# A change to a kernel

A Trainium2 kernel in Tile. Each change is traced through the code before it is run; then its result is given, and at the end why.

## The inputs

From the reference program:

~~~python
D_MODEL = 1024
BATCH = 1
SEQ = 2048
DEPTH = 1
DEC_BATCH = 1
DEC_SEQ = 32
PAST_LEN = 128
CHUNK = 64
HEAD_DIM = 64
N_HEADS_A = 4
N_HEADS_B = 8
WIDTH_A = N_HEADS_A * 2 * HEAD_DIM
WIDTH_B = N_HEADS_B * HEAD_DIM
MIX_WIDTH = WIDTH_A + WIDTH_B
IN_COLS = 3 * WIDTH_A + 3 * WIDTH_B
D_FF = 4 * D_MODEL
D_PLE = 256
N_BUCKETS = 32
MAX_DISTANCE = 128
BAND_CHUNKS = 8
WINDOW_B = BAND_CHUNKS * CHUNK
BAND_LEN = WINDOW_B + CHUNK
REL_CLIP = 128
Q_BLOCK = 128
EPS = 1e-6
SUBLN_EPS = 1e-5
NEG = -1e30
kernel_name = "hymba_diff_band_stream_step"
_drawn_inputs = setup_inputs
def setup_inputs(seed: int = 0) -> dict:
    key = jax.random.key(seed)
    ks = jax.random.split(key, 32)
    f32 = jnp.float32
    nrm = lambda k, shape, s: jax.random.normal(k, shape, f32) * s
    cache_b_len = min(WINDOW_B, PAST_LEN)
    return {
        "x_prompt": nrm(ks[0], (BATCH, SEQ, D_MODEL), 1.0),
        "x_sample": nrm(ks[1], (DEC_BATCH, DEC_SEQ, D_MODEL), 1.0),
        "cache_a_k": nrm(ks[2], (DEPTH, DEC_BATCH, PAST_LEN, N_HEADS_A, 2, HEAD_DIM), 1.0),
        "cache_a_v": nrm(ks[3], (DEPTH, DEC_BATCH, PAST_LEN, N_HEADS_A, 2 * HEAD_DIM), 1.0),
        "cache_b_k": nrm(ks[4], (DEPTH, DEC_BATCH, cache_b_len, N_HEADS_B, HEAD_DIM), 1.0),
        "cache_b_v": nrm(ks[5], (DEPTH, DEC_BATCH, cache_b_len, N_HEADS_B, HEAD_DIM), 1.0),
        "p_prompt": nrm(ks[6], (DEPTH, BATCH, SEQ, D_PLE), 1.0),
        "p_sample": nrm(ks[7], (DEPTH, DEC_BATCH, DEC_SEQ, D_PLE), 1.0),
        "t5_table": nrm(ks[8], (N_BUCKETS, N_HEADS_A), 0.5),
        "g_attn": 1.0 + nrm(ks[9], (DEPTH, D_MODEL), 0.02),
        "w_in": nrm(ks[10], (DEPTH, D_MODEL, IN_COLS), D_MODEL ** -0.5),
        "lambda_q1": nrm(ks[11], (DEPTH, HEAD_DIM), 0.1),
        "lambda_k1": nrm(ks[12], (DEPTH, HEAD_DIM), 0.1),
        "lambda_q2": nrm(ks[13], (DEPTH, HEAD_DIM), 0.1),
        "lambda_k2": nrm(ks[14], (DEPTH, HEAD_DIM), 0.1),
        "subln_g": 1.0 + nrm(ks[15], (DEPTH, 2 * HEAD_DIM), 0.02),
        "band_table": nrm(ks[16], (DEPTH, 2 * REL_CLIP + 1, N_HEADS_B), 0.5),
        "out_norm_b": 1.0 + nrm(ks[17], (DEPTH, WIDTH_B), 0.02),
        "w_out": nrm(ks[18], (DEPTH, MIX_WIDTH, D_MODEL), MIX_WIDTH ** -0.5),
        "g_mlp": 1.0 + nrm(ks[19], (DEPTH, D_MODEL), 0.02),
        "w_up": nrm(ks[20], (DEPTH, D_MODEL, D_FF), D_MODEL ** -0.5),
        "w_down": nrm(ks[21], (DEPTH, D_FF, D_MODEL), D_FF ** -0.5),
        "w_ple_gate": nrm(ks[22], (DEPTH, D_MODEL, D_MODEL), D_MODEL ** -0.5),
        "w_ple_proj": nrm(ks[23], (DEPTH, D_PLE, D_MODEL), D_PLE ** -0.5),
        "g_final": 1.0 + nrm(ks[24], (D_MODEL,), 0.02),
    }
def setup_inputs(seed=0):
    import zlib
    import numpy as np
    out = dict(_drawn_inputs(seed))
    spreads = {}
    factors = {'lambda_k2': 3.428,
     'subln_g': 6.488,
     'out_norm_b': 5.487,
     'g_mlp': 3.777,
     'g_final': 2.847}
    for name, (base, spread) in spreads.items():
        noise = np.random.default_rng([zlib.crc32(name.encode()), seed]).standard_normal(out[name].shape)
        drawn = base * np.exp(spread * noise) if base else spread * noise
        out[name] = __import__('jax').numpy.asarray(drawn.astype(out[name].dtype))
    for name, factor in factors.items():
        out[name] = (out[name] * factor).astype(out[name].dtype)
    return out
~~~

## The kernel

This version passes the check below. Parts that the changes do not touch are left out, as marked.

~~~python
import math
from contextlib import ExitStack
from itertools import chain, islice
import numpy as np
import concourse.bacc as bacc
import concourse.bass as bass
import concourse.tile as tile
from concourse import mybir
from concourse.bass_utils import run_bass_kernel_spmd
from concourse.masks import make_identity
F32 = mybir.dt.float32
F32R = mybir.dt.float32r
# ... lines 13 to 15 left out
PSUM = bass.MemoryType.PSUM
P = 128
D = 1024
SP = 2048
SS = 32
T = SP + SS
PAST = 128
# ... lines 23 to 25 left out
DPLE = 256
# ... lines 27 to 30 left out
BLK = 544
# ... lines 32 to 37 left out
BN = {0: 512, 1: 512, 2: 512, 3: 544}
HALVES = [(0, 1), (2, 3)]
# ... lines 40 to 59 left out
MM = 2
# ... lines 61 to 69 left out
def drain(gen):
    for _ in gen:
        pass
def weave2(main, sides, at):
    n = 0
    for _ in main:
# ... lines 76 to 79 left out
    for side in sides:
        drain(side)
def weave(main, side, step, i=0, n=1):
    for _ in main:
        if i % step == 0:
            for _ in range(n):
                next(side, None)
        i += 1
    drain(side)
class Rings:
    def __init__(self, *rings):
        self.rings, self.i = rings, 0
    def tile(self, *args, **kw):
        pool, kw["tag"] = self.rings[self.i % len(self.rings)]
        self.i += 1
        return pool.tile(*args, **kw)
# ... lines 96 to 98 left out
    def tile(self, *args, bufs=1, **kw):
        return self.pool.tile(*args, bufs=max(bufs - self.cap, 1), **kw)
class Parts:
    def __init__(self, tiles, per):
        self.tiles, self.per = tiles, per
# ... lines 104 to 106 left out
class Sized:
    def __init__(self, pool, aw, whole=False):
        self.pool, self.aw, self.whole = pool, aw, whole
    def tile(self, *args, **kw):
        return self.pool.tile(*args, **kw)
class Kern:
    def __init__(self, tc, a):
# ... lines 114 to 116 left out
        self.nt = 3
        self.pieces = None
    def dma(self, dst, src):
        if dst.dtype == F32R:
            dst = dst.bitcast(F32)
        if src.dtype == F32R:
            src = src.bitcast(F32)
        return self.nc.sync.dma_start(dst, src)
    def pool_tt(self, out, a, b, op):
        nc = self.nc
        if len(out.shape) == 2:
            n = out.shape[1]
            m = -(-n // PW)
            for i in range(m):
                sl = slice(n * i // m, n * (i + 1) // m)
                nc.gpsimd.tensor_tensor(out[:, sl], a[:, sl], b[:, sl], op=op)
            return
        k, n = out.shape[1:]
# ... lines 135 to 139 left out
        for i in range(0, k, s):
            sl = slice(i, min(i + s, k))
            nc.gpsimd.tensor_tensor(out[:, sl], a[:, sl], b[:, sl], op=op)
    def split(self, hi, lo, raw, hi_eng="act", lo_eng="pool"):
        nc = self.nc
        if hi_eng == "act":
            nc.scalar.activation(hi, raw, AF.Copy)
        else:
            nc.vector.tensor_copy(hi, raw)
        if lo_eng == "pool":
            self.pool_tt(lo, raw, hi.bitcast(F32), ALU.subtract)
        else:
            nc.vector.tensor_tensor(lo, raw, hi.bitcast(F32), op=ALU.subtract)
    def wunit(self, src, shape, hi_eng="act", lo_eng="pool", pool=None):
        nc = self.nc
        raw = self.rawp.tile([P] + shape, F32, bufs=2, name="wr")
        self.dma(raw, src)
        if self.pieces is not None:
            n = shape[0] // 2
            parts = []
            for x in range(2):
                parts.append(self.piece([n] + shape[1:]))
                self.split(*parts[x], raw[:, n * x : n * x + n], hi_eng, lo_eng)
            return tuple(Parts([p[i] for p in parts], n) for i in range(2))
        if pool is None:
            hi = self.wp.tile([P] + shape, F32R, tag="wh", bufs=3, name="wh")
            lo = self.wp.tile([P] + shape, F32R, tag="wl", bufs=3, name="wl")
        else:
            hi = pool.tile([P] + shape, F32R, tag="wh0", bufs=4, name="wh0")
            lo = pool.tile([P] + shape, F32R, tag="wl0", bufs=4, name="wl0")
        self.split(hi, lo, raw, hi_eng, lo_eng)
        return hi, lo
    def piece(self, shape):
        return [r.tile([P] + shape, F32R, name="piece") for r in self.pieces]
    def mm3(self, ps, terms, start=True, stop=True):
        nc = self.nc
        n = len(terms)
        for i, (lh, ll, rh, rl) in enumerate(terms):
            nc.tensor.matmul(ps, lh, rh, start=start and i == 0, stop=False)
            nc.tensor.matmul(ps, lh, rl, start=False, stop=False)
            nc.tensor.matmul(ps, ll, rh, start=False, stop=stop and i == n - 1)
    def rsqrt(self, pool, src, n, scale, eps, eng, tag="rs", np_=P, bufs=None, out=None, vtag=None):
        nc = self.nc
        v = pool.tile([P, n], F32, tag=vtag or tag + "v", bufs=bufs, name="rsv")[:np_]
        nc.scalar.activation(v, src, AF.Copy, scale=scale, bias=eps)
        y0 = pool.tile([P, n], F32, tag=tag + "y", bufs=bufs, name="rsy")[:np_]
        nc.scalar.activation(y0, v, AF.Ln)
        nc.scalar.activation(y0, y0, AF.Exp, scale=-0.5)
        eng.tensor_tensor(v, v, y0, op=ALU.mult)
        eng.tensor_tensor(v, v, y0, op=ALU.mult)
        eng.tensor_scalar(v, v, -0.5, 1.5, op0=ALU.mult, op1=ALU.add)
        out = y0 if out is None else out
        eng.tensor_tensor(out, y0, v, op=ALU.mult)
        return out
    def xsrc(self, t0, n):
        a = self.a
        if t0 < SP:
            return a["x_prompt"][0, t0 : t0 + n, :]
        return a["x_sample"][0, t0 - SP : t0 - SP + n, :]
    def consts(self, cp):
        nc, a = self.nc, self.a
        self.ident = cp.tile([P, P], F32, name="ident")
        make_identity(nc, self.ident)
        ones = cp.tile([P, P], F32, name="ones")
        nc.gpsimd.memset(ones, 1.0)
        self.ones = cp.tile([P, P], F32R, name="ones_r")
# ... lines 206 to 224 stand in the diff
        lv = wk.tile([P, 4, HD], F32, name="lv")
        for i, n in enumerate(("lambda_q1", "lambda_k1", "lambda_q2", "lambda_k2")):
            self.dma(lv[:, i], a[n].broadcast_to([P, HD]))
        pr = wk.tile([P, 2, HD], F32, name="lpr")
        nc.vector.tensor_tensor(pr[:, 0], lv[:, 0], lv[:, 1], op=ALU.mult)
        nc.vector.tensor_tensor(pr[:, 1], lv[:, 2], lv[:, 3], op=ALU.mult)
        s = wk.tile([P, 2], F32, name="lsum")
        nc.vector.tensor_reduce(s, pr, axis=AX.X, op=ALU.add)
        e = wk.tile([P, 2], F32, name="lexp")
        nc.scalar.activation(e, s, AF.Exp)
        self.nlam = cp.tile([P, 1], F32, name="nlam")
        nc.vector.tensor_tensor(self.nlam, e[:, 1:2], e[:, 0:1], op=ALU.subtract)
        nc.vector.tensor_scalar(self.nlam, self.nlam, -LAM_INIT, None, op0=ALU.add)
    def biases(self, wk, ps):
# ... lines 239 to 247 left out
        pa = ps.tile([P, 512], F32, tag="tp", name="pa")
# ... lines 249 to 251 left out
        nc.vector.tensor_scalar(va, va, va[:, 0:1], None, op0=ALU.subtract)
        vb = wk.tile([8, 768], F32, name="vb_row")
        for c0, n in ((0, 512), (512, 256)):
            pb = ps.tile([P, 512], F32, tag="tp", name="pb")
# ... lines 256 to 258 left out
        self.dba = self.dram([4, P * 384], F32, "dba")
        self.dbb = self.dram([8, P * 768], F32, "dbb")
        ra = self.dram([4, 384], F32, "ra")
        rb = self.dram([8, 768], F32, "rb")
        self.dma(ra, va)
        self.dma(rb, vb)
        for h in range(4):
            self.dma(
                self.dba[h].rearrange("(r c) -> r c", c=384), ra[h : h + 1].broadcast_to([P, 384])
            )
        for h in range(8):
            self.dma(
                self.dbb[h].rearrange("(r c) -> r c", c=768), rb[h : h + 1].broadcast_to([P, 768])
            )
    def dram(self, shape, dt, name):
        return self.dp.tile(shape, dt, name=name)
# ... lines 275 to 277 left out
        src = self.dba[h, 127 : 127 + P * 383].rearrange("(p c) -> p c", c=383)[:, :256]
        self.dma(t[:, 256:512], src)
        nc.gpsimd.memset(t[:, 0:256], 0.0)
        nc.gpsimd.memset(t[0:64, 448:512], NEG)
        return t
    def bias_b(self, pool, h):
        nc = self.nc
        t = pool.tile([P, 640], F32, tag="bb", bufs=2, name="bb")
        src = self.dbb[h, 127 : 127 + P * 767].rearrange("(p c) -> p c", c=767)[:, :640]
        self.dma(t, src)
        nc.gpsimd.memset(t[0:64, 576:640], NEG)
# ... lines 289 to 295 stand in the diff
        self.oT = self.dram([P, 8, T], F32, "oT")
# ... lines 297 to 303 stand in the diff
        self.rb[b] = sg.tile([P, BLK], F32, tag="rbt", bufs=3, name="rbt")
    def prep(self, b, acts, pp, mm, tag, first=None):
        nc = self.nc
        aH, aL = acts[b]
# ... lines 308 to 338 stand in the diff
                nc.tensor.transpose(rp[:, c0 % 512 : c0 % 512 + n], r.broadcast_to([n, P]), self.ident[:n, :n])
            late.append(spread)
            yield
        rp = mm.tile([P, 512], F32, tag=tag, name="rp")
        for f in late[:4]:
            f()
        nc.scalar.activation(self.rb[b][:, :512], rp, AF.Copy)
        if b == 3:
            rp = mm.tile([P, 512], F32, tag=tag, name="rp")
            late[4]()
            nc.scalar.activation(self.rb[b][:, 512 : 512 + SS], rp[:, :SS], AF.Copy)
    def ktok(self, b):
        if b < 3:
            return [(0, 512 * b, 512)]
        return [(0, 512 * b, 512), (512, SP + PAST, SS)]
    def vunits(self, grp, c, **kw):
        col = 1536 * grp + 1024 + 256 * c
        wv = self.a["w_in"][0][:, col : col + 256].rearrange("(k p) c -> p k c", p=P)
        return [self.wunit(wv[:, 4 * i : 4 * i + 4], [4, 256], **kw) for i in range(2)]
    def vtile(self, b, i, grp, c, u, acts, sg, mm):
        nc, a = self.nc, self.a
        dv = 128 if grp == 0 else 64
        vo_p, vo_s = (a["va_p"], a["va_s"]) if grp == 0 else (a["vb_p"], a["vb_s"])
        aH, aL = acts[b]
        c0, n = toks(b)[i]
        t0 = 512 * b + c0
        ps = mm.tile([P, 512], F32, tag="mm", name="vps")
        self.mm3(
            ps[:n, :256],
            [
                (aH[:, k, c0 : c0 + n], aL[:, k, c0 : c0 + n], u[k // 4][0][:, k % 4], u[k // 4][1][:, k % 4])
# ... lines 370 to 372 left out
        raw = sg.tile([P, 256], F32, tag="vraw", bufs=2, name="vraw")
        nc.scalar.activation(raw[:n], ps[:n, :256], AF.Copy, scale=self.rcol[:n, 4 * b + i : 4 * b + i + 1])
        hl = sg.tile([P, 256 // dv, 2, dv], F32R, tag="vhl", bufs=2, name="vhl")
        r3 = raw.rearrange("p (h d) -> p h d", d=dv)
        self.split(hl[:n, :, 0], hl[:n, :, 1], r3[:n], "dve", "dve")
        row = t0 if t0 < SP else t0 + PAST
        self.dma(
            self.vS[grp][row : row + n, 512 * c : 512 * c + 512],
# ... lines 381 to 388 left out
    def proj(self, half, grp, acts, sg, mm, tp, vs=range(2), gs=range(4)):
# ... lines 390 to 400 left out
        for g in gs:
            gi = 4 * grp + g
            for kind in range(2):
                col = base + 512 * kind + P * g
                wh, wl = self.wunit(W[:, col : col + P].rearrange("(k p) c -> p k c", p=P), [8, P])
                for b in half:
                    aH, aL = acts[b]
                    hi = sg.tile([P, BLK], F32R, tag="qh", bufs=2, name="qh")
                    lo = sg.tile([P, BLK], F32R, tag="ql", bufs=2, name="ql")
                    if kind == 1:
                        raw = sg.tile([P, BLK], F32, tag="kr", bufs=2, name="kr")
                    for s0, n in SUBS[b]:
                        ps = mm.tile([P, 512], F32, tag="mm", name="qps")
# ... lines 414 to 429 left out
                        else:
                            r_ = raw[:, s0 : s0 + n]
                            nc.vector.tensor_tensor(r_, ps[:, :n], rb, op=ALU.mult)
                        self.split(h_, l_, r_, "act", "pool")
                    if kind == 0:
                        for i, t in enumerate((hi, lo)):
# ... lines 436 to 439 left out
                            if b == 3:
                                self.dma(
                                    self.qS[gi, :, :, 8, i, :SS].rearrange("m r c -> (m r) c"), t[:, 512 : 512 + SS]
                                )
                        yield
                        continue
                    for i, t in enumerate((hi, lo)):
                        for c0, kc, n in self.ktok(b):
                            self.dma(self.kS[gi, i, :, kc : kc + n], t[:, c0 : c0 + n])
                    yield
                    def knat(b=b, g=g, raw=raw):
                        if grp == 0 or b == 3:
                            tps = tp.tile([P, 4, P], F32, tag="mm", name="ktp")
                            for i in range(4):
                                nc.tensor.transpose(tps[:, i], raw[:, i * P : i * P + P], self.ident)
                            kn = sg.tile([P, 4, P], F32, tag="kn", bufs=2, name="kn")
                            nc.scalar.activation(kn, tps, AF.Copy)
                            t0 = 512 * b if grp == 0 else 0
                            self.dma(
                                ko_p[t0 : t0 + 512, P * g : P * g + P].rearrange("(i p) c -> p i c", p=P), kn
                            )
                        if b == 3:
                            tps = tp.tile([P, 4, P], F32, tag="mm", name="ktp2")
                            nc.tensor.transpose(tps[:SS, 0], raw[:, 512:544], self.ident)
                            kn = sg.tile([P, 4, P], F32, tag="kn", bufs=2, name="kn2")
                            nc.scalar.activation(kn[:SS, 0], tps[:SS, 0], AF.Copy)
                            self.dma(ko_s[:, P * g : P * g + P], kn[:SS, 0])
                    if grp == 0 or b == 3:
                        late.append(knat)
        while late:
            late.pop(0)()
        yield
    def caches(self, sg, tp):
# ... lines 473 to 488 stand in the diff
                for g in range(4):
                    self.dma(
                        self.kS[4 * grp + g, i, :, SP : SP + PAST], t[:, P * g : P * g + P]
                    )
            for c in range(2):
                raw = sg.tile([P, 256], F32, tag="vraw", bufs=2, name="cvr")
                self.dma(raw, cv[:, 256 * c : 256 * c + 256])
                hl = sg.tile([P, nh // 2, 2, dv], F32R, tag="vhl", bufs=2, name="cvhl")
                r3 = raw.rearrange("p (h d) -> p h d", d=dv)
                self.split(hl[:, :, 0], hl[:, :, 1], r3, "dve", "pool")
                self.dma(
                    self.vS[grp][SP : SP + PAST, 512 * c : 512 * c + 512],
                    hl.rearrange("p a b d -> p (a b d)"),
                )
    def load_q(self, q, gi, ms, j, n=1):
        for d in range(2):
            dst = q[64 * d : 64 * d + 64]
            if j is None:
                for i, m in enumerate(ms):
                    self.dma(dst[:, i, :, :SS], self.qS[gi, m, :, 8, :, :SS])
# ... lines 509 to 517 left out
    def attn_a(self, js, pool, ps_s, ps_t, ps_o):
# ... lines 519 to 522 left out
        for g in range(4):
            ba = self.bias_a(pool, g)
            kts = [pool.tile([P, 2, 1024], F32R, tag="ka", bufs=2 if self.small else 3, name="ka") for _ in range(0, nk, 1024)]
            if last:
                ks = pool.tile([P, 2, PAST + SS], F32R, tag="ks", bufs=1, name="ks")
# ... lines 528 to 540 left out
    def attn_a_pair(self, g, j, ka, ba, pool, ps_s, ps_t, ps_o, late):
# ... lines 542 to 614 left out
        for c0 in range(0, len(kts), 4):
# ... lines 616 to 634 left out
            for qi, w in enumerate(ws):
# ... lines 636 to 639 left out
                tp = ps_t.tile([P, 4, P], F32, tag="tp", name="tpp")
# ... lines 641 to 669 left out
        nc.vector.scalar_tensor_tensor(os_, os_, self.g_sub, r, op0=ALU.mult, op1=ALU.mult)
# ... lines 671 to 722 left out
    def attn_b_pair(self, h, j, kt, v, kb, bb, q, t1, pool, ps_s, ps_t, ps_o, step, late):
# ... lines 724 to 732 left out
        for qi, t in enumerate(tiles):
# ... lines 734 to 748 left out
            def first(qi=qi, nr=nr, k0=k0, n=n, b0=b0, nb=nb, w=w, held=held):
                e = pool.tile([P, 640], F32, tag="e", bufs=4, name="eb")[:nr, :n]
                st = pool.tile([P, 5], F32, tag="st", bufs=4, name="stb")[:nr]
# ... lines 752 to 765 left out
                nc.vector.reciprocal(st[:, 2:3], st[:, 1:2])
                nc.scalar.activation(e, e, AF.Copy, scale=st[:, 2:3])
                return ins.ins
            def second(qi=qi, nr=nr, kts=kts, held=held, end=t is tiles[-1]):
# ... lines 770 to 773 left out
                for x0 in range(0, len(kts), 4):
                    ch = kts[x0 : x0 + 4]
                    tp = ps_t.tile([P, 4, P], F32, tag="tp", name="tpb")
                    for x, (i, kn) in enumerate(ch):
                        nc.tensor.transpose(
                            tp[:kn, x, :nr], e[:, P * (x0 + x) : P * (x0 + x) + kn], self.ident[:nr, :nr]
                        )
                    groups = [(0, len(ch), P)] if not samp else [(0, 1, P), (1, 1, SS)]
                    for a0, na, kn in groups:
                        sl = ch[0][0] - kfirst + a0
                        h_, l_ = (p[:kn, sl : sl + na, i, P * qi : P * qi + nr] for i in range(2))
                        s_ = tp[:kn, a0 : a0 + na, :nr]
                        nc.scalar.activation(h_, s_, AF.Copy)
                        nc.vector.tensor_tensor(l_, s_, h_.bitcast(F32), op=ALU.subtract)
# ... lines 788 to 791 left out
    def attn_b_out(self, samp, nq, spans, kfirst, kb, v, p, t1, ps_o):
        nc = self.nc
        o = ps_o.tile([P, 512], F32, tag="o", name="ob").rearrange("p (i c) -> p i c", i=2)
        if samp:
            order = [(0, P, 0, nq), (1, SS, 0, nq)]
        else:
            s0 = [i for i, _ in spans[0]]
            s1 = [i for i, _ in spans[1]]
            both = [i for i in s0 if i in s1]
            order = [(i, P, 0, 256) for i in both]
            order += [(i, P, 0, 128) for i in s0 if i not in s1]
            order += [(i, P, 128, 256) for i in s1 if i not in s0]
        for x, (i, kn, qa, qb) in enumerate(order):
            vt = v[:kn, (SP - kb) // P + i] if samp else v[:kn, i - kb // P]
            nc.tensor.matmul(
                o[:, :, qa:qb], vt, p[:kn, i - kfirst, :, qa:qb], start=x == 0, stop=x == len(order) - 1
            )
# ... lines 809 to 841 stand in the diff
        return t
    def onorm(self, b, wk, ps, tag, dst):
        nc = self.nc
        n, t0 = BN[b], 512 * b
        sq = wk.tile([P, BLK], F32, tag="acc", bufs=2, name="sqacc")[:, :n]
        for k in range(4, 8):
            raw = self.raw_o(wk, k, t0, n)
            if k == 4:
                nc.scalar.activation(sq, raw, AF.Square)
            else:
                nc.scalar.activation(raw, raw, AF.Square)
                self.pool_tt(sq, sq, raw, ALU.add)
        yield from self.colnorm2(sq, b, 1.0 / 512, wk, ps, tag, dst, [])
    def oload(self, b, wk, up, out):
        nc = self.nc
        n, t0 = BN[b], 512 * b
        if up.whole:
            oact = [up.tile([P, 8, up.aw], F32R, tag="act", name="oact") for _ in range(2)]
            oact = [[t[:, k, :n] for k in range(8)] for t in oact]
        else:
            oact = [[up.tile([P, up.aw], F32R, tag="u", name="ou")[:, :n] for k in range(8)] for _ in range(2)]
        out[b] = oact
        for k in range(8):
            if k == 4:
                r = wk.tile([P, BLK], F32, tag="r", bufs=2, name="rb")[:, :n]
                self.dma(r, self.rB[:, t0 : t0 + n])
            raw = self.raw_o(wk, k, t0, n)
            if k >= 4:
                nc.vector.scalar_tensor_tensor(
                    raw, raw, self.g_b[:, k - 4 : k - 3], r, op0=ALU.mult, op1=ALU.mult
                )
            self.split(oact[0][k], oact[1][k], raw, "act", "dve")
            yield
    def outproj(self, b, wk, oact, ps, acc):
        nc, a = self.nc, self.a
        n, t0 = BN[b], 512 * b
        W = a["w_out"][0]
        sq = wk.tile([P, BLK], F32, tag="acc", bufs=2, name="sqacc2")[:, :n]
        acc.append(sq)
        for d in range(8):
            wh, wl = self.wunit(W[:, P * d : P * d + P].rearrange("(k p) c -> p k c", p=P), [8, P])
            h = wk.tile([P, BLK], F32, tag="tmp", bufs=self.nt, name="hd")[:, :n]
            self.dma(h, self.xT[:, d, t0 : t0 + n])
            for s0, sn in SUBS[b]:
                p = ps.tile([P, 512], F32, tag="mm", name="ops")[:, :sn]
# ... lines 887 to 896 left out
            else:
                tmp = wk.tile([P, BLK], F32, tag="tmp", bufs=self.nt, name="tmp")[:, :n]
# ... lines 899 to 902 left out
    def cnorm(self, b, wk, act, out, r=None):
        nc = self.nc
        n, t0 = BN[b], 512 * b
# ... lines 906 to 911 left out
        for k in range(8):
            tmp = wk.tile([P, BLK], F32, tag="tmp", bufs=self.nt, name="tmp")[:, :n]
# ... lines 914 to 919 left out
    def cparts(self, b, wk, cs, out, r):
        nc = self.nc
        n, t0 = BN[b], 512 * b
# ... lines 923 to 926 left out
        for k in range(4):
            c = []
            for i in range(2):
                tmp = wk.tile([P, BLK], F32, tag="tmp", bufs=self.nt, name="tmp")[:, :n]
                kk = k + 4 * i
# ... lines 932 to 937 left out
            raw = {"b11": b11, "b21": b21, "b22": b22, "t3": b22, "t1": b12, "t2": b11, "t4": b21}
            def parts(*which):
# ... lines 940 to 948 left out
    def cstage(self, b, up, out, r):
        nc = self.nc
        n, t0 = BN[b], 512 * b
# ... lines 952 to 954 left out
        def parts(k, *which):
# ... lines 956 to 960 left out
        for k in range(4):
            c = []
            for i in range(2):
                tmp = up.tile([P, up.aw], F32, tag="u", name="ct")[:, :n]
                kk = k + 4 * i
# ... lines 966 to 989 left out
    def colnorm(self, *args):
        out = []
        drain(self.colnorm2(*args, out))
# ... lines 993 to 995 left out
        n, t0, subs = BN[b], 512 * b, SUBS[b]
# ... lines 997 to 1017 left out
    def mlp_up(self, ch, nf, blocks, st, wk, up, mm):
# ... lines 1019 to 1024 left out
        for f, b in order:
# ... lines 1026 to 1033 left out
            for s0, sn in SUBS[b]:
                ps = mm.tile([P, 512], F32, tag="mm", name="ups")[:, :sn]
# ... lines 1036 to 1039 left out
                r = wk.tile([P, BLK], F32, tag="tmp", bufs=self.nt, name="relu")[:, :sn]
# ... lines 1041 to 1044 left out
    def mlp_down(self, ch, nf, blocks, us, st, wk, mm):
# ... lines 1046 to 1048 left out
        for dh in range(nf):
# ... lines 1050 to 1055 left out
            for d in range(nd):
                dd = nd * dh + d
                for b in blocks:
                    h = st[b][0]
                    for s0, sn in SUBS[b]:
                        ps = mm.tile([P, 512], F32, tag="mm", name="dps")[:, :sn]
# ... lines 1062 to 1086 left out
        for _ in c:
# ... lines 1088 to 1091 left out
    def mlp7(self, b, hh, box, ops, wk, up, mm, md):
# ... lines 1093 to 1096 left out
        def downs(ch, us):
            for dh in range(2):
# ... lines 1099 to 1102 left out
                for d in range(4):
                    for s0, sn in SUBS[b]:
                        ps = md.tile([P, 512], F32, tag="mm", name="dps")[:, :sn]
# ... lines 1106 to 1121 left out
        def prod(out, more, w, x):
            ps = banks.tile([P, 512], F32, name="ups")[:, :m]
# ... lines 1124 to 1133 left out
        def tmp(name, w):
            return wk.tile([P, BLK], F32, tag="tmp", bufs=self.nt, name=name)[:, :w]
# ... lines 1136 to 1138 left out
                raws.append(self.rawp.tile([P, 4, 256], F32, bufs=2, name="wr"))
# ... lines 1140 to 1168 left out
        drain(g)
        h = hh.tile([P, 8, BLK], F32, tag="h", name="h")
# ... lines 1171 to 1173 left out
        for ch in range(DFF // (2 * P)):
            if ch > 0:
                w = {}
                drain(weights(ch, w, self.piece))
            us = []
            for f in range(2):
                us.append([up.tile([P, up.aw], F32R, tag="u", name=x)[:, :n] for x in ("uh", "ul")])
            r0, r1 = tmp("r0", n), tmp("r1", n)
            c11, c12, c21, c22 = r0[:, :m], r0[:, m:], r1[:, :m], r1[:, m:]
            t1 = prod(tmp("t1", m), None, w["a11"], "b11")
            prod(c11, t1, w["a12"], "b21")
            u2 = prod(tmp("u2", m), t1, w["s2"], "t2")
            next(prev, None)
            t5 = prod(tmp("t5", m), None, w["s1"], "t1")
            next(prev, None)
            u3 = prod(tmp("u3", m), u2, w["s3"], "t3")
# ... lines 1190 to 1198 left out
            drain(prev)
            prev = downs(ch, us)
            yield
        drain(prev)
    def gfin(self, pool):
        self.gf = pool.tile([P, D], F32, name="gf")
        self.dma(self.gf, self.a["g_final"].unsqueeze(0).broadcast_to([P, D]))
    def hparts(self, b, wk, up, out):
        n, t0 = BN[b], 512 * b
        hH, hL = [[up.tile([P, BLK], F32R, tag="u", name="hu")[:, :n] for k in range(8)] for _ in range(2)]
        out.append((hH, hL))
        for k in range(8):
            raw = wk.tile([P, BLK], F32, tag="tmp", bufs=self.nt, name="hraw")[:, :n]
            self.dma(raw, self.hS[:, k, t0 : t0 + n])
            self.split(hH[k], hL[k], raw, "act", "dve" if k % 2 else "pool")
            if k in (2, 5):
                yield
    def gate(self, b, h, up, act, md, wk=None, made=None):
        nc, a = self.nc, self.a
# ... lines 1218 to 1226 stand in the diff
            hc = [act.tile([P, 4, 272], F32R, tag="cs", name="hc").rearrange("p a b -> p (a b)") for _ in range(8)]
            hH, hL = [[hc[4 * i + k // 2][:, BLK * (k % 2) : BLK * (k % 2) + n] for k in range(8)] for i in range(2)]
        elif wk is None:
            hH = act.tile([P, 8, act.aw], F32R, tag="act", name="hH")
            hL = act.tile([P, 8, act.aw], F32R, tag="act", name="hL")
            hH, hL = [[t[:, k, :n] for k in range(8)] for t in (hH, hL)]
        else:
            hH, hL = [[up.tile([P, BLK], F32R, tag="u", name="hu")[:, :n] for k in range(8)] for _ in range(2)]
        if made is None:
            for k in range(8):
                self.split(hH[k], hL[k], h[:, k, :n], "act", "dve" if k % 2 else "pool")
        for dq in range(2):
# ... lines 1239 to 1241 left out
            for d4 in range(4):
                d = 4 * dq + d4
                wh, wl = self.wunit(Wg[:, P * d : P * d + P].rearrange("(k p) c -> p k c", p=P), [8, P])
                for s0, sn in SUBS[b]:
                    pg = md.tile([P, 512], F32, tag="mm", name="gps")[:, :sn]
# ... lines 1247 to 1250 left out
                    sg = (
                        up.tile([P, BLK], F32, tag="u", name="sig") if wk is None
                        else wk.tile([P, BLK], F32, tag="tmp", bufs=self.nt, name="sig")
                    )[:, :sn]
                    nc.scalar.activation(sg, pg, AF.Abs)
                    nc.scalar.activation(sg, sg, AF.Exp, scale=-1.0)
                    nc.scalar.activation(sg, sg, AF.Ln, bias=1.0)
                    end = b == 3 and d >= 6
                    nc.vector.scalar_tensor_tensor(sg, pg, 0.0, sg, op0=ALU.min, op1=ALU.subtract)
                    nc.scalar.activation(sg, sg, AF.Exp)
                    pq = md.tile([P, 512], F32, tag="mm", name="pps")[:, :sn]
                    self.mm3(
                        pq,
                        [
                            (
                                ph[:, k, P * d4 : P * d4 + P],
                                pl[:, k, P * d4 : P * d4 + P],
                                pT[0][k][:, s0 : s0 + sn],
                                pT[1][k][:, s0 : s0 + sn],
# ... lines 1270 to 1280 left out
    def final(self, b, h, up, fk, mm, md=None):
        nc, a = self.nc, self.a
        t0 = 512 * b
        sts, yns = {}, {}
        phased = md is not None
        def side(c0, tn, q):
# ... lines 1287 to 1290 left out
            st = sts[c0]
            yp = (md if phased and q == 1 else mm).tile([P, 512], F32, tag="mm", name="yp")
# ... lines 1293 to 1332 left out
        for c0, tn in toks(b):
            side(c0, tn, 0)
            side(c0, tn, 1)
            st = sts[c0]
# ... lines 1337 to 1339 left out
    def run(self):
        tc, nc, a = self.tc, self.nc, self.a
        with ExitStack() as top:
# ... lines 1343 to 1352 left out
            self.rawp = Rings((self.wp, "wr"))
# ... lines 1354 to 1357 left out
            mm = Rings((mz, "mm"), (mz, "mm"), (opened(mmx, "mmx", 1, PSUM), "mm"))
            tp = mm
            psx = ExitStack()
            ps_s = opened(psx, "pss", 4 - MM, PSUM, "right")
            ps_t = opened(psx, "pst", 2, PSUM, "right")
# ... lines 1363 to 1368 left out
            with ExitStack() as x:
                pp = opened(x, "pp0", 3, side="right")
                wv = opened(x, "wv0", 1, side="right")
                acts = {b: self.actpair() for b in HALVES[0]}
                for b in HALVES[0]:
# ... lines 1374 to 1377 left out
                ring = Rings((ps_s, "s"), (ps_t, "tp"))
                todo = [(b, i) for b in HALVES[0] for i in range(4)]
                gen = (y for b in HALVES[0] for y in self.prep(b, acts, pp, ring, "s", first if b == 0 else None))
# ... lines 1381 to 1383 left out
                units.append(self.vunits(0, 1, pool=wv))
                self.gains(cp)
                for b, i in todo:
                    for c in range(2):
                        self.vtile(b, i, 0, c, units[c], acts, sg, mm)
                    next(gen, None)
            ppx = ExitStack()
            pp = opened(ppx, "pp", 1)
            self.rawp = Rings((self.wp, "wr"), (opened(ppx, "wr3", 1), "wr"))
            with ExitStack() as x:
# ... lines 1394 to 1401 stand in the diff
                pool = opened(x, "a0", 1, side="right")
                for js in JA0:
                    self.attn_a(js, pool, ps_s, ps_t, ps_o)
            drain(self.proj((0,), 1, acts, sg, mm, tp))
            def lifted(gen):
                while True:
                    with tc.high_priority(tc.tile_snap_priority() - mark):
                        done = next(gen, self) is self
                    if done:
                        return
                    yield
            acts[2] = self.actpair()
            self.rows(2, sg)
            weave(self.proj((1,), 1, acts, sg, mm, tp), lifted(self.prep(2, acts, pp, mm, "mm")), 3)
            acts[3] = self.actpair()
# ... lines 1417 to 1419 left out
            for js in JB[: len(JB) // 2]:
                self.attn_b(js, bp, ps_s, ps_t, ps_o)
            weave(self.proj((2,), 1, acts, sg, mm, tp), lifted(self.prep(3, acts, pp, mm, "mm")), 3)
            ppx.close()
            self.rawp = Rings((self.wp, "wr"))
            self.caches(sg, tp)
            drain(self.proj((3,), 1, acts, sg, mm, tp))
            wqx = ExitStack()
            wq = opened(wqx, "wq", 1, side="right")
            for js in JB[len(JB) // 2 :]:
                self.attn_b(js, bp, ps_s, ps_t, ps_o)
            def proj_a():
                yield from self.proj(HALVES[1], 0, acts, sg, mm, tp, gs=range(GS))
                for b in HALVES[1]:
                    yield from self.proj((b,), 0, acts, sg, mm, tp, vs=(), gs=range(GS, 4))
            weave2(proj_a(), [self.onorm(b, wq, mm, "mm", self.rB) for b in HALVES[0]], ONP)
# ... lines 1436 to 1440 left out
            drain(self.oload(0, wq, actq, oa))
# ... lines 1442 to 1453 left out
            acc, cn, st = {}, {}, {}
# ... lines 1455 to 1459 left out
            with ExitStack() as x:
                oq = Sized(opened(x, "oq", 2), 512, True)
                weave(self.outproj(0, wk, oa[0], mm, acc[0]), self.oload(1, wk, oq, oa), 1, 0, OW)
                weave(self.outproj(1, wk, oa[1], mm, acc[1]), norms(0, actq, mm), 1, 1)
            hq = opened(sq_, "hq", 1)
            uq = Sized(opened(sq_, "uq", 8), 512)
            up = Sized(opened(top, "uh", 20, side="right"), BLK)
            oxs = ExitStack()
            ox = opened(oxs, "ox", 1, side="right")
            def hload(pool, w, b):
                h = pool.tile([P, 8, w], F32, tag="h", name="h")
                self.dma(h[:, :, : BN[b]], self.hS[:, :, 512 * b : 512 * b + BN[b]])
                return h
            for b in HALVES[0]:
                if b == 1:
                    drain(self.cnorm(1, wk, actq, cn))
                    drain(self.oload(2, ox, up, oa))
# ... lines 1477 to 1479 left out
                if b == 0:
                    next(m)
                    self.colnorm(acc[1][0], 1, 1.0 / D, wk, mm, "mm", self.rS)
                weave2(m, [self.onorm(i, wk, mm, "mm", self.rB) for i in HALVES[1]] if b == 0 else [], ONQ)
                if b == 0:
                    self.dma(self.hS[:, :, 512 * b : 512 * b + 512], h)
            drain(self.gate(1, h, uq, actq, mm))
# ... lines 1487 to 1489 left out
            md = opened(top, "md", 8 - MM, PSUM, "right")
            drain(self.final(1, h, uq, fk, mm))
            sq_.close()
            wpx.close()
            self.wp = opened(top, "wp4", 6)
            wx = opened(top, "wx", 2, side="right")
            self.sums = wx
            self.pieces = [Rings(*[(self.wp, t)] * 3, (wx, t)) for t in ("wh", "wl")]
            wk = opened(top, "wk4", 1, side="right")
            fk = opened(top, "fk4", 1, side="right")
            self.nt = 8
            self.rawp = Rings((self.wp, "wr"), (wk, "wr"))
            self.gfin(fk)
            cs = Sized(opened(top, "cs", 14, side="right"), None)
            ops = {}
            with ExitStack() as x:
                act = Sized(opened(x, "acth", 2), BLK, True)
                weave(self.outproj(2, wk, oa[2], md, acc[2]), self.oload(3, wk, act, oa), 1, 0, 2)
                g = self.outproj(3, wk, oa[3], md, acc[3])
                made = []
                hp = self.hparts(0, wk, up, made)
                for _ in range(3):
                    next(g)
                    next(hp, None)
                r2 = self.colnorm(acc[2][0], 2, 1.0 / D, wk, mm, "mm", None)
                c = self.cparts(2, wk, cs, ops, r2)
                weave(g, islice(c, 2), 1)
            hh = [opened(top, f"hh{i}", 1) for i in range(2)]
            h = hload(hh[0], BLK, 0)
            g = self.gate(0, h, up, None, md, wk, made[0])
            next(g)
            box = []
            m = self.mlp7(2, hh[1], box, ops[2], wk, up, mm, md)
            weave(g, self.along(c, m), 1)
            f = self.final(0, h, up, fk, mm)
            for _ in range(2):
                next(m)
            h = box[0]
            r3 = self.colnorm(acc[3][0], 3, 1.0 / D, wk, mm, "mm", None)
            parts = {}
            weave(m, chain(f, self.cstage(3, up, parts, r3)), 1)
            g = self.gate(2, h, up, None, md, wk)
            next(g)
            self.cload(3, cs, ops, parts)
            box = []
            m = self.mlp7(3, hh[0], box, ops[3], wk, up, mm, md)
            weave(g, self.along(iter(range(3)), m), 1)
            f = self.final(2, h, up, fk, mm)
            for _ in range(2):
                next(m)
            h = box[0]
            weave(m, f, 1)
            g = self.gate(3, h, up, cs, md)
            f = self.final(3, h, up, fk, mm, md)
            for _ in range(5):
                next(g)
            for _ in range(3):
                next(g)
                next(f, None)
                next(f, None)
            drain(f)
OUTS = {
    "y_prompt": (1, SP, D),
    "y_sample": (1, SS, D),
    "ka_p": (SP, 512),
    "va_p": (SP, 512),
    "kb_p": (512, 512),
    "vb_p": (512, 512),
    "ka_s": (SS, 512),
    "va_s": (SS, 512),
# ... lines 1560 to 1569 stand in the diff
    for n, v in arrays.items():
        a[n] = nc.dram_tensor(n, v.shape, mybir.dt.from_np(v.dtype), kind="ExternalInput").ap()
    for n, s in OUTS.items():
        a[n] = nc.dram_tensor(n, s, F32, kind="ExternalOutput").ap()
    with tile.TileContext(nc, schedule_with_timeline_sim=True) as tc:
        Kern(tc, a).run()
    r = run_bass_kernel_spmd(nc, [arrays], core_ids=[0]).results[0]
    return (
        r["y_prompt"],
        r["y_sample"],
        r["ka_p"].reshape(1, 1, SP, 4, 2, HD),
        r["va_p"].reshape(1, 1, SP, 4, 2 * HD),
        r["kb_p"].reshape(1, 1, 512, 8, HD),
        r["vb_p"].reshape(1, 1, 512, 8, HD),
        r["ka_s"].reshape(1, 1, SS, 4, 2, HD),
        r["va_s"].reshape(1, 1, SS, 4, 2 * HD),
        r["kb_s"].reshape(1, 1, SS, 8, HD),
        r["vb_s"].reshape(1, 1, SS, 8, HD),
    )
~~~

## The check

Each version is built for the chip and then run in the instruction-level simulator with its race detector on. The run must end, and the outputs must be finite and agree with the reference within bounds. A version can fail by a data race, a semaphore race, a deadlock, NaN or inf, wrong values, a read of memory that it has not written, or a refusal by the build. The simulator fills memory that was never written with NaN and refuses most reads of bytes that still belong to an earlier tile. Tile gives a tile its slot at its first write; tiles of one tag take their slots in the order in which the code first writes them, while other ready work may be reordered; a deadlock over slots is found when the kernel is built.

## Change 1, to the kernel above

~~~diff
--- before.py
+++ after.py
@@ -206,19 +206,19 @@
         nc.vector.tensor_copy(self.ones, ones)
         def cols(name, ap, k):
             t = cp.tile([P, k], F32, name=name)
-            self.dma(t, ap.rearrange("(k p) -> p k", p=P))
+            self.dma(t, ap)
             return t
-        self.g_attn = cols("g_attn_s", a["g_attn"][0], 8)
+        self.g_attn = cols("g_attn_s", a["g_attn"], 8)
         self.rcol = cp.tile([P, 17], F32, name="rcol")
     def gains(self, cp):
         nc, a = self.nc, self.a
         def cols(name, ap, k):
             t = cp.tile([P, k], F32, name=name)
-            self.dma(t, ap.rearrange("(k p) -> p k", p=P))
+            self.dma(t, ap)
             return t
-        self.g_mlp = cols("g_mlp_s", a["g_mlp"][0], 8)
-        self.g_b = cols("g_b_s", a["out_norm_b"][0], 4)
-        self.g_sub = cols("g_sub_s", a["subln_g"][0], 1)
+        self.g_mlp = cols("g_mlp_s", a["g_mlp"], 8)
+        self.g_b = cols("g_b_s", a["out_norm_b"], 4)
+        self.g_sub = cols("g_sub_s", a["subln_g"], 1)
         nc.vector.tensor_scalar(self.g_sub, self.g_sub, 1.0 - LAM_INIT, None, op0=ALU.mult)
     def lam(self, cp, wk):
         nc, a = self.nc, self.a
@@ -289,7 +289,8 @@
         nc.gpsimd.memset(t[64:128, 0:64], NEG)
         return t
     def scratch(self):
-        self.xT = self.dram([P, 8, T], F32, "xT")
+        self.xT = self.a["x_t"]
+        self.pT = self.a["p_t"]
         self.qS = self.dram([8, 2, 64, 9, 2, 256], F32, "qS")
         self.kS = self.dram([8, 2, P, KC], F32, "kS")
         self.vS = [self.dram([KC, D], F32, "vSa"), self.dram([KC, D], F32, "vSb")]
@@ -297,7 +298,6 @@
         self.hS = self.dram([P, 8, T], F32, "hS")
         self.rS = self.dram([P, T], F32, "rS")
         self.rB = self.dram([P, T], F32, "rB")
-        self.pS = self.dram([P, 2, 2, T], F32, "pS")
     def actpair(self):
         return [self.act.tile([P, 8, BLK], F32R, tag="act", name=n) for n in ("aH", "aL")]
     def rows(self, b, sg):
@@ -308,31 +308,18 @@
         late = []
         for i, (c0, n) in enumerate(toks(b)):
             t0 = 512 * b + c0
-            x = pp.tile([P, D], F32, tag="x", name="x")
-            self.dma(x[:n], self.xsrc(t0, n))
+            xt = pp.tile([P, 8, P], F32, tag="xt", name="xt")
+            self.dma(xt[:, :, :n], self.xT[:, :, t0 : t0 + n])
             if first is not None:
                 first()
                 first = None
-            xt = pp.tile([P, 8, P], F32, tag="xt", name="xt")
+            x = pp.tile([P, D], F32, tag="x", name="x")
+            self.dma(x[:n], self.xsrc(t0, n))
+            xg = xt[:, :, :n]
+            nc.vector.tensor_tensor(xg, xg, self.g_attn.unsqueeze(2).broadcast_to([P, 8, n]), op=ALU.mult)
+            self.split(aH[:, :, c0 : c0 + n], aL[:, :, c0 : c0 + n], xg, "act", "dve")
             st = pp.tile([P, 1], F32, tag="st", name="st")
-            nc.scalar.activation(
-                xt[:n].rearrange("p a b -> p (a b)"), x[:n], AF.Square, accum_out=st[:n]
-            )
-            for h in range(2):
-                xp = mm.tile([P, 4, P], F32, tag=tag, name="xp")
-                for k in range(4):
-                    kk = 4 * h + k
-                    nc.tensor.transpose(xp[:, k, :n], x[:n, kk * P : kk * P + P], self.ident[:n, :n])
-                for k in range(4):
-                    kk = 4 * h + k
-                    g = self.g_attn[:, kk : kk + 1]
-                    hi, lo = aH[:, kk, c0 : c0 + n], aL[:, kk, c0 : c0 + n]
-                    nc.scalar.activation(hi, xp[:, k, :n], AF.Copy, scale=g)
-                    nc.vector.scalar_tensor_tensor(
-                        lo, xp[:, k, :n], g, hi.bitcast(F32), op0=ALU.mult, op1=ALU.subtract
-                    )
-                nc.vector.tensor_copy(xt[:, 4 * h : 4 * h + 4, :n], xp[:, :, :n])
-            self.dma(self.xT[:, :, t0 : t0 + n], xt[:, :, :n])
+            nc.scalar.activation(x[:n], x[:n], AF.Square, accum_out=st[:n])
             r = self.rcol[:n, 4 * b + i : 4 * b + i + 1]
             self.rsqrt(pp, st[:n], 1, 1.0 / D, EPS, nc.vector, "r1", n, out=r)
             def spread(r=r, c0=c0, n=n):
@@ -473,16 +460,12 @@
         nc, a = self.nc, self.a
         for grp in range(2):
             nh, dv = (4, 128) if grp == 0 else (8, 64)
-            ck = a["cache_a_k"] if grp == 0 else a["cache_b_k"]
+            ck = a["ck_t"][grp]
             cv = a["cache_a_v"] if grp == 0 else a["cache_b_v"]
-            kn = sg.tile([P, 512], F32, tag="kn", bufs=2, name="ckn")
-            self.dma(kn, ck)
-            tps = tp.tile([P, 4, P], F32, tag="mm", name="ctp")
-            for g in range(4):
-                nc.tensor.transpose(tps[:, g], kn[:, P * g : P * g + P], self.ident)
+            tf = sg.tile([P, BLK], F32, tag="kr", bufs=2, name="ckr")[:, :512]
+            self.dma(tf, ck)
             hi = sg.tile([P, BLK], F32R, tag="qh", bufs=2, name="ckh")[:, :512]
             lo = sg.tile([P, BLK], F32R, tag="ql", bufs=2, name="ckl")[:, :512]
-            tf = tps.rearrange("p a b -> p (a b)")
             nc.scalar.activation(hi, tf, AF.Copy)
             nc.vector.tensor_tensor(lo, tf, hi.bitcast(F32), op=ALU.subtract)
             for i, t in enumerate((hi, lo)):
@@ -809,33 +792,6 @@
         nc.scalar.activation(t1, o[64:128, 0, :nq], AF.Copy)
         nc.vector.tensor_tensor(t1, o[0:64, 0, :nq], t1, op=ALU.add)
         nc.vector.tensor_tensor(t1, o[0:64, 1, :nq], t1, op=ALU.add)
-    def prep_p(self, sg, wk, ps):
-        nc, a = self.nc, self.a
-        for b in range(4):
-            t0 = 512 * b
-            n = BN[b]
-            pn = wk.tile([P, 5, DPLE], F32, tag="pn", bufs=2, name="pn")
-            self.dma(pn[:, :4], a["p_prompt"][0, 0, t0 : t0 + 512].rearrange("(i p) c -> p i c", p=P))
-            if b == 3:
-                self.dma(pn[:SS, 4], a["p_sample"][0, 0])
-            for k in range(2):
-                hi = sg.tile([P, BLK], F32R, tag="qh", bufs=2, name="pph")
-                lo = sg.tile([P, BLK], F32R, tag="ql", bufs=2, name="ppl")
-                pieces = [(0, 512)] + ([(512, SS)] if b == 3 else [])
-                for c0, w in pieces:
-                    tp = ps.tile([P, 512], F32, tag="tp", name="ppt")
-                    for i in range(max(w // P, 1)):
-                        m = min(w, P)
-                        nc.tensor.transpose(
-                            tp[:, P * i : P * i + m], pn[:m, c0 // P + i, P * k : P * k + P], self.ident[:m, :m]
-                        )
-                    nc.scalar.activation(hi[:, c0 : c0 + w], tp[:, :w], AF.Copy)
-                    nc.vector.tensor_tensor(
-                        lo[:, c0 : c0 + w], tp[:, :w], hi[:, c0 : c0 + w].bitcast(F32), op=ALU.subtract
-                    )
-                self.dma(self.pS[:, 0, k, t0 : t0 + n], hi[:, :n])
-                self.dma(self.pS[:, 1, k, t0 : t0 + n], lo[:, :n])
-                yield
     def raw_o(self, wk, k, t0, n):
         t = wk.tile([P, BLK], F32, tag="tmp", bufs=self.nt, name="oraw")[:, :n]
         self.dma(t, self.oT[:, k, t0 : t0 + n])
@@ -1218,9 +1174,10 @@
         n, t0 = BN[b], 512 * b
         Wg, Wp = a["w_ple_gate"][0], a["w_ple_proj"][0]
         pT = [[up.tile([P, BLK], F32R, tag="u", name="pT") for _ in range(2)] for _ in range(2)]
-        for i in range(2):
-            for k in range(2):
-                self.dma(pT[i][k][:, :n], self.pS[:, i, k, t0 : t0 + n])
+        for k in range(2):
+            raw = up.tile([P, BLK if up.aw is None else up.aw], F32, tag="u", name="praw")[:, :n]
+            self.dma(raw, self.pT[:, k, t0 : t0 + n])
+            self.split(pT[0][k][:, :n], pT[1][k][:, :n], raw, "act", "dve")
         if made is not None:
             hH, hL = made
         elif wk is None and act.aw is None:
@@ -1394,8 +1351,7 @@
                 wk = opened(x, "setup", 1, side="right")
                 self.lam(cp, wk)
                 self.biases(wk, ps_t)
-                qk = self.proj(HALVES[0], 0, acts, sg, mm, Rings((ps_t, "tp")), vs=())
-                weave(qk, self.prep_p(sg, wk, ps_t), 2)
+                drain(self.proj(HALVES[0], 0, acts, sg, mm, Rings((ps_t, "tp")), vs=()))
             self.small = True
             mark = tc.tile_snap_priority()
             with ExitStack() as x:
@@ -1560,10 +1516,19 @@
     "kb_s": (SS, 512),
     "vb_s": (SS, 512),
 }
+def columns(*parts):
+    t = np.concatenate(parts).T
+    return np.ascontiguousarray(t.reshape(-1, P, T).transpose(1, 0, 2))
 def kernel(**inputs):
     arrays = {k: np.ascontiguousarray(v) for k, v in inputs.items()}
-    for n in ("cache_a_k", "cache_a_v", "cache_b_k", "cache_b_v"):
+    for n in ("cache_a_v", "cache_b_v"):
         arrays[n] = arrays[n].reshape(PAST, 512)
+    ck = [arrays.pop(n).reshape(PAST, 4, P) for n in ("cache_a_k", "cache_b_k")]
+    arrays["ck_t"] = np.ascontiguousarray(np.stack(ck).transpose(0, 3, 2, 1)).reshape(2, P, 512)
+    arrays["x_t"] = columns(arrays["x_prompt"][0], arrays["x_sample"][0])
+    arrays["p_t"] = columns(arrays.pop("p_prompt")[0, 0], arrays.pop("p_sample")[0, 0])
+    for n in ("g_attn", "g_mlp", "out_norm_b", "subln_g"):
+        arrays[n] = np.ascontiguousarray(arrays[n].reshape(-1, P).T)
     arrays["onehot_a"], arrays["onehot_b"] = onehots()
     nc = bacc.Bacc("TRN2", target_bir_lowering=False, num_devices=1, dynamic_dma_scratch_size=1024)
     a = {}
~~~

### Trace

**1. The hunks, in order.**
- a. `consts`/`gains`: `cols` loads `a[name]` directly into `[P,k]` tiles.
- b. `scratch`: `xT` and `pT` become the inputs `x_t` and `p_t`; DRAM tile `pS` is removed.
- c. `prep`: `xt` (tag "xt") is loaded from `xT`, scaled in place and split into `aH/aL`. Square runs in place on `x` (tag "x"). The PSUM `xp` tiles and the store to `xT` go.
- d. `caches`: `tf` (pool `sg`, tag "kr", bufs=2) is loaded from `ck_t[grp]`. The "kn" tile and the PSUM `ctp` tile go.
- e. `prep_p` is removed, with its tags "pn", "qh", "ql", "tp".
- f. `gate`: two `praw` tiles of tag "u" in `up`, each split into `pT[0][k]`, `pT[1][k]`.
- g. `run`: `drain(proj)` replaces the weave with `prep_p`.
- h. Host side: `columns`, `ck_t`, transposed gains.

**2. Gains (a, h).** `reshape(-1, P).T` of (1,1024) gives [128,8] with `[p,k] = g[128k+p]`, the same as `"(k p) -> p k"`. `out_norm_b` becomes [128,4] and `subln_g` becomes [128,1], matching k = 4 and 1. `g_final` is not reshaped, and `gfin` still reads it as (1024,). No printed line reads `a["g_attn"][0]` any more.

**3. `columns`.** The concatenation is (2080,1024); `.T` is (1024,2080); the reshape is (8,128,2080); the transpose is (128,8,2080). So `x_t[p,k,t] = x[t,128k+p]`. The old store wrote `xp[:,k,:n]`, the transpose of `x[:n, kk*P:kk*P+P]`, unscaled, to `xT[:, :, t0:t0+n]`, which is the same content. `outproj` reads `self.xT[:, d, t0:t0+n]` and still gets unscaled x, because the gain is applied only to the SBUF copy. No printed line writes `xT`. For p: (2080,256) gives (128,2,2080), indexed `[:, k, t0:t0+n]`. For b=3 that is 1536:2080, which ends at T.

**4. `prep` values.** For b=0, i=0: t0=0, n=128. For b=3, i=4: c0=512, t0=2048, n=32, columns 2048:2080, which hold `x_sample`. `xg = xt[:, :, :n]` is exactly the region the DMA wrote, so no unwritten column is read at n=32. The old hi was round(x·g) and lo was x·g − hi. The new code forms x·g in fp32 and `split` gives the same pair. `broadcast_to([P,8,n])` steps 0 in the last dim and keeps the partition in dim 0. Both SBUF inputs start at partition 0, so the quadrant hang of the Trainium skill page "VectorE: DVE Perf Modes" is not set up. `consts` writes `g_attn`; the old `prep` read it at the same place.

**5. In-place Square.** Does overwriting `x` harm a later reader? The transposes were its only other readers and are gone. The diff shows `rsqrt` reading `st[:n]` only. Output and input are the same full pattern, `x[:n]`, written by the DMA just above. On VectorE the order is mult, then `lo = raw − hi`, with ScalarE's Copy between; these are tile dependencies that Tile orders.

**6. `prep` slots.** Pool "pp" has 1 buf; its tags "x" (4096 B), "xt" (4096 B) and "st" are the same tags and sizes as before. Each token needs one `xt` and one `x`, and both are released within the token. The split waits on `aH/aL` slots of tag "act", as the old activation did, so `xt` is held during that wait where `x` and `xp` were held before. No release of "act" that it waits for depends on the `pp` tiles held meanwhile. PSUM allocations from `mm`/`ring` drop by two per token, which only shifts the ring index. The single `yield` per token stays, so the weave counts are unchanged.

**7. `caches` layout.** The old `tps[:, g]` was the transpose of `kn[:, 128g:128g+128]`, so `tf[c, 128g+t] = ck[t,128g+c]`. New: the stack is (grp,t,g,c); `transpose(0,3,2,1)` gives (grp,c,g,t); the reshape is (2,128,512), indexed `[c,128g+t]`. These agree. `a["ck_t"][grp]` is [128,512], and so is `tf`.

**8. Tag "kr".** It has shape [P,BLK] and bufs=2 in `proj` as well. Can pending `knat` closures hold both slots? `caches` is called after the weave of `proj((2,),1,…)` has ended, and `proj` closes with `while late: late.pop(0)()`. For grp=1, b=2 no `knat` is queued. Each `tf` is released after its Copy and subtract, so grp 0 and grp 1 pass through freely.

**9. Removal of `prep_p`.** Its waits were on "pn", on "qh"/"ql" and on `ps_t` "tp". The only printed reader of `pS` was `gate`, now replaced. Removing it lowers the pressure on those tags.

**10. `gate`, tag "u", pool `uq` (8 bufs).** The call is `self.gate(1, h, uq, actq, mm)` with wk None. First-write order: praw0, pT[0][0], pT[1][0], praw1, pT[0][1], pT[1][1]. The peak is 4 pT + 1 praw = 5, or 6 if praw0 is still held. Each `praw` is released after its split. `hH/hL` come from `act`, so after that 4 slots are pinned and 4 remain for `sig`. `praw` is [P,512] since `up.aw`=512, and n=512. `pT` is [P,BLK] in the same tag, so the slot size does not grow.

**11. Pool `up` (20 bufs), gate 0.** `hparts` holds 16 tiles (`hH`, `hL`), which gate 0 reads throughout. Before the change that was 16+4 = 20, exactly full, with `sig` taken from `wk`. Does `praw` overflow it? Run by hand:
- praw0 → 17
- pT[0][0] → 18
- pT[1][0] → 19; praw0 is released → 18
- praw1 → 19
- pT[0][1] → 20
- pT[1][1] needs a slot while praw1 is still held, because `lo = raw − hi` reads praw1 as it first writes pT[1][1].

The count at that point is 16 + pT[0][0] + pT[1][0] + pT[0][1] + praw1 = 20, and pT[1][1] is the 21st.

**12. Can any of the 20 be released?** The comprehension in `hparts` makes 2×8 = 16 tiles. The generator yields at k=2 and k=5, so three `next(hp, None)` calls run k=0..2, 3..5 and 6..7; all 16 are written before gate 0. With `made` given, `hH, hL = made`, and they are the gate matmul's operands for every d from 0 to 7 (those term lines are left out). Each d also takes `pq` from `md` and reads `pT[1][k]` for k=0,1. At d=0, `pq` waits on pT[1][1].

Could all eight `pg` groups run ahead and free `hH`? They need `md` slots, and "mm" tiles are first written in code order: pg0, pq0, pg1, and so on. pq0's first matmul needs only k=0, so it can take its slot. Each `pq` then stays open waiting for pT[1][1]. `md` has 8−MM = 6 slots, so after pq0..pq5 are open, pg6 finds no slot. In more detail, pg5 needs a slot while pq0–4 hold 5, pq5 takes the sixth, and pg6 blocks. `hH/hL` are therefore never released. pT[0][0], pT[1][0] and pT[0][1] wait on the same `pq` groups, and praw1 waits on pT[1][1]. The cycle is closed.

**13. Remaining gates.** Gate 2 writes pT first (peak 5) and then 16 `hu` tiles, so it settles at 20 after praw is released. Gate 3 takes `hc` from `cs`. Neither adds a new cycle.

**14. Weighing.** Steps 2–10 and 13 show matching layouts and legal operands. Steps 11–12 show 21 live tiles of tag "u" against `opened(top, "uh", 20)` in gate 0, on every schedule. The forecast is a slot deadlock reported at build.

Verdict before the run: it deadlocks (chance of passing: 6 in 100).

### Result

The version deadlocked.

~~~text
DeadlockException: Deadlock detected!
Tile pT_24319 (needed by I-24327, InstTensorTensor from kernel.py::152) is waiting for a slot of tag 'u' of pool 'uh' (bufs=20); all of that tag's slots are held by hu_23681, hu_23682, hu_23683, hu_23684, hu_23685, hu_23686, hu_23687, hu_23688, hu_23689, hu_23690, hu_23691, hu_23692, hu_23693, hu_23694, hu_23695, hu_23696, pT_24316, pT_24317, pT_24318, praw_24324.
Tile h_24858 (needed by I-24859, InstDMACopy from kernel.py::124) is waiting for a slot of tag 'h' (without tag= or offset=, a tile's tag is its name) of pool 'hh1' (bufs=1); all of that tag's slots are held by lead_24665.
Tile wr_25070 (needed by I-25071, InstDMACopy from kernel.py::124) is waiting for a slot of tag 'wr' (without tag= or offset=, a tile's tag is its name) of pool 'wp4' (bufs=2); all of that tag's slots are held by wr_24668, wr_24979.
Tile piece_24847 (needed by I-24853, InstActivation from kernel.py::146) is waiting for a slot of tag 'wh' of pool 'wp4' (bufs=6); all of that tag's slots are held by piece_24335, piece_24602, piece_24741, piece_24746, piece_24794, piece_24845.
Tile piece_24983 (needed by I-24991, InstActivation from kernel.py::146) is waiting for a slot of tag 'wh' of pool 'wx' (bufs=2); all of that tag's slots are held by piece_24607, piece_24799.
Tile wr_25254 (needed by I-25255, InstDMACopy from kernel.py::124) is waiting for a slot of tag 'wr' (without tag= or offset=, a tile's tag is its name) of pool 'wk4' (bufs=2); all of that tag's slots are held by wr_24981, wr_25164.
Tile gps_24751 (needed by I-24752, InstMatmult from kernel.py::178) is waiting for a slot of tag 'mm' of pool 'md' (bufs=6); all of that tag's slots are held by pps_24383, pps_24436, pps_24513, pps_24590, pps_24655, pps_24729.
If the tiles on a line above must be live at the same time, raise bufs= for their tag or give some of them another tag.
  line 1539, in kernel: with tile.TileContext(nc, schedule_with_timeline_sim=True) as tc:
~~~

## Trying a fix

Step 11 found this. The message's pT_24319 is pT[1][1], refused by pool 'uh' (bufs=20): sixteen hu tiles, three pT tiles and praw_24324 hold every slot. A repair needs praw outside tag "u"; wk's "tmp" already serves hraw and sig there.

~~~diff
--- before.py
+++ after.py
@@ -1176,5 +1176,8 @@
         pT = [[up.tile([P, BLK], F32R, tag="u", name="pT") for _ in range(2)] for _ in range(2)]
         for k in range(2):
-            raw = up.tile([P, BLK if up.aw is None else up.aw], F32, tag="u", name="praw")[:, :n]
+            raw = (
+                up.tile([P, up.aw], F32, tag="u", name="praw") if wk is None
+                else wk.tile([P, BLK], F32, tag="tmp", bufs=self.nt, name="praw")
+            )[:, :n]
             self.dma(raw, self.pT[:, k, t0 : t0 + n])
             self.split(pT[0][k][:, :n], pT[1][k][:, :n], raw, "act", "dve")
~~~

Gate 0 then needs 16 hu plus 4 pT tiles, exactly the 20 slots. Each praw passes through "tmp" with 8 buffers of the same size, so space does not grow, and its release needs only the two pT slots. Gates 1 and 3 keep praw in "u", where the count leaves room. Left-out users of "tmp" could still close a cycle, and a later fault may have been hidden, but sig already shares that tag. Chance of passing: 87 in 100.

The patched version passed the check.

The run confirms that gate 0 builds once `praw` leaves tag "u", and that gates 1 and 3 build with it there. It does not show gate 2 with `praw` in "u", and the patched version was not run on a chip. The patch cures the fault for the check and keeps the whole change; `praw` now shares `wk`'s "tmp" slots, so the only waits that it adds are for those slots. "A repair needs praw outside tag "u"" is too strong: a 21st buffer, if space allows, was another place, not tried.

## Why change 1 failed

The deciding rule comes from the code and the check: a tile takes its slot at its first write, and `split` writes `lo` while reading `raw`, so the source and both outputs are live together. Before the change, a DMA from `pS` wrote each `pT` tile directly, with no staging tile, and gate 0 filled the tag exactly.

On a chip. The build stops while the instructions are being ordered, so no program exists and nothing reaches a chip.

The trace in hindsight. Step 11 decided it by its count at `pT[1][1]`. Step 12 closed the cycle while noting that the `pg` term lines are left out; the message confirms it, with six `pps` tiles holding `md` and gps_24751 waiting.

Step 6's single `yield` per token and step 8's emptying of `late` hold in printed lines. Step 6 looks only at pool "pp"; the `prep` calls for `HALVES[0]` use "pp0", which is opened with 3, and the step leaves that pool out. Steps 10 and 13 counted only the tiles of `gate` and left out other holders of tag "u"; in pool "uh" the printed lines of `mlp7` and `cstage` also take such tiles. The patched version keeps `praw` in tag "u" where `wk` is None, which covers gates 1 and 3, so the run bears out those two placements. Its gate 2 takes `praw` from "tmp", so step 13's count for gate 2 with `praw` in "u" is not run.

To carry over. When a change adds a staging tile to a tag, count at each call site the tiles of that tag already pinned against `bufs`, with the source and both outputs of a split live at once. A tag that the passing code fills exactly with pinned tiles at that call site has no room for it there, unless the staging tile can be released before the last of those slots is needed.
